# A change to a kernel

A Trainium2 kernel in Tile for eight cores. Each change is traced through the code before it is run; then its result is given, and at the end why.

## The inputs

From the reference program:

~~~python
D_MODEL = 1024
BATCH = 1
SEQ = 256
DEPTH = 2
N_A = DEPTH // 2
PLE_DIM = 256
NORM_EPS = 1e-6
L2_EPS = 1e-6
GDN_QK_HEADS = 8
GDN_V_HEADS = 16
GDN_HEAD_DIM = 128
GDN_CONV = 4
GDN_CHUNK = 64
GDN_QK_W = GDN_QK_HEADS * GDN_HEAD_DIM
GDN_V_W = GDN_V_HEADS * GDN_HEAD_DIM
GDN_CONV_W = 2 * GDN_QK_W + GDN_V_W
GDN_IN_W = GDN_CONV_W + GDN_V_W + 2 * GDN_V_HEADS
NSA_HEADS = 16
NSA_GROUPS = 4
NSA_HEAD_DIM = 64
NSA_REP = NSA_HEADS // NSA_GROUPS
CMP_BLOCK = 32
CMP_STRIDE = 16
CMP_HIDDEN = 256
SEL_BLOCK = 64
SEL_TOPK = 16
WINDOW = 512
Q_BLOCK = 128
FORCED_SCORE = 1e4
NSA_Q_W = NSA_HEADS * NSA_HEAD_DIM
NSA_QG_W = NSA_Q_W + 3 * NSA_HEADS
NSA_KV_W = 6 * NSA_GROUPS * NSA_HEAD_DIM
FFN_HIDDEN = ((8 * D_MODEL + 3 * 256 - 1) // (3 * 256)) * 256
kernel_name = "yoco_gdn_nsa_hybrid"
_drawn_inputs = setup_float32
def setup_float32(seed: int = 0) -> dict:
    key = jax.random.key(0)
    ks = jax.random.split(key, 24)
    f32 = jnp.float32
    n_b = DEPTH - N_A
    def nrm(k, shape, fan_in):
        return jax.random.normal(k, shape, f32) * (fan_in ** -0.5)
    def gain(k, shape):
        return 1.0 + 0.05 * jax.random.normal(k, shape, f32)
    dt = jnp.exp(jax.random.uniform(ks[10], (N_A, GDN_V_HEADS), f32, math.log(1e-3), math.log(1e-1)))
    return {
        "x": jax.random.normal(ks[0], (BATCH, SEQ, D_MODEL), f32),
        "p": jax.random.normal(ks[1], (DEPTH, BATCH, SEQ, PLE_DIM), f32),
        "mix_pre_norm": gain(ks[2], (DEPTH, D_MODEL)),
        "mix_post_norm": gain(ks[3], (DEPTH, D_MODEL)),
        "ffn_pre_norm": gain(ks[4], (DEPTH, D_MODEL)),
        "ffn_post_norm": gain(ks[5], (DEPTH, D_MODEL)),
        "gdn_w_in": nrm(ks[6], (N_A, D_MODEL, GDN_IN_W), D_MODEL),
        "gdn_conv_w": nrm(ks[7], (N_A, GDN_CONV, GDN_CONV_W), GDN_CONV),
        "gdn_a_log": jnp.log(jax.random.uniform(ks[8], (N_A, GDN_V_HEADS), f32, 1.0, 16.0)),
        "gdn_dt_bias": dt + jnp.log(-jnp.expm1(-dt)),
        "gdn_o_norm": gain(ks[9], (N_A, GDN_HEAD_DIM)),
        "gdn_w_out": nrm(ks[11], (N_A, GDN_V_W, D_MODEL), GDN_V_W),
        "kv_norm": gain(ks[12], (D_MODEL,)),
        "kv_w": nrm(ks[13], (D_MODEL, NSA_KV_W), D_MODEL),
        "cmp_pos": 0.1 * jax.random.normal(ks[14], (2, CMP_BLOCK, NSA_HEAD_DIM), f32),
        "cmp_w1": nrm(ks[15], (2, CMP_BLOCK * NSA_HEAD_DIM, CMP_HIDDEN), CMP_BLOCK * NSA_HEAD_DIM),
        "cmp_w2": nrm(ks[16], (2, CMP_HIDDEN, NSA_HEAD_DIM), CMP_HIDDEN),
        "nsa_w_qg": nrm(ks[17], (n_b, D_MODEL, NSA_QG_W), D_MODEL),
        "nsa_w_o": nrm(ks[18], (n_b, NSA_Q_W, D_MODEL), NSA_Q_W),
        "ffn_w_in": nrm(ks[19], (DEPTH, D_MODEL, 2 * FFN_HIDDEN), D_MODEL),
        "ffn_w_out": nrm(ks[20], (DEPTH, FFN_HIDDEN, D_MODEL), FFN_HIDDEN),
        "ple_w_in": nrm(ks[21], (DEPTH, PLE_DIM, D_MODEL), PLE_DIM),
        "ple_w_gate": nrm(ks[22], (DEPTH, D_MODEL, D_MODEL), D_MODEL),
    }
def setup_float32(seed=0):
    import zlib
    import numpy as np
    out = dict(_drawn_inputs(seed))
    spreads = {}
    factors = {}
    for name, (base, spread) in spreads.items():
        noise = np.random.default_rng([zlib.crc32(name.encode()), seed]).standard_normal(out[name].shape)
        drawn = base * np.exp(spread * noise) if base else spread * noise
        out[name] = __import__('jax').numpy.asarray(drawn.astype(out[name].dtype))
    for name, factor in factors.items():
        out[name] = (out[name] * factor).astype(out[name].dtype)
    return out
def setup_inputs():
    return {k: jnp.asarray(v).astype(jnp.bfloat16) for k, v in setup_float32(0).items()}
~~~

## The kernel

This version passes the check below. Parts that the changes do not touch are left out, as marked.

~~~python
import math
from concourse import mybir
import concourse.bass as bass
F32 = mybir.dt.float32
BF = mybir.dt.bfloat16
AF = mybir.ActivationFunctionType
OP = mybir.AluOpType
AX = mybir.AxisListType
EIGHT = ("core_a", "core_b", "hbm")
LNEXP = "natural_log_exp_and_others"
SILU = "silu_and_others"
NEG = -1.0e30
# ... lines 13 to 19 left out
def kernel(tc, ins, outs):
# ... lines 21 to 28 left out
    ):
        def ps(name, dt=F32, tag="bank"):
            return PP.tile([128, 512 if dt == F32 else 1024], dt, name=name, tag=tag, bufs=5 if tag == "bank" else 1) if tag != "h2" else wbank
        def sb(shape, dt, name):
            return S.tile(shape, dt, name=name)
        def mm(o, l, r, start=True, stop=True):
            nc.tensor.matmul(o, lhsT=l, rhs=r, start=start, stop=stop)
        def tt(eng, o, a, b, op):
            eng.tensor_tensor(out=o, in0=a, in1=b, op=op)
        def ts(o, a, s1, op0, s2=None, op1=OP.bypass, eng=None):
            (eng or nc.vector).tensor_scalar(o, a, s1, s2, op0, op1)
        V, A, G, T = nc.vector, nc.scalar, nc.gpsimd, nc.tensor
# ... lines 41 to 43 left out
        def warm(n):
            for _ in range(n):
                mm(wbank[:], wsrc[:, 0:128], wsrc[:])
# ... lines 47 to 67 left out
        wqkv = W.tile([128, 8, 512], BF, name="wqkv", tag="wqkv")
# ... lines 69 to 79 left out
        wgo = W.tile([128, 2, 1024], BF, name="wgo")
        load(wgo[:], ins["gdn_w_out"][0].rearrange("(h p) n -> p h n", p=128))
        def load_ffn(i, gate=None):
            fi = ins["ffn_w_in"][i].rearrange("(k p) n -> p k n", p=128)
            wg_ = W.tile([128, 8, 352], BF, name=f"wg{i}", tag="wg")
            if gate is not None:
                V.tensor_copy(wg_[0:1, 0, 0:1], gate)
            wu_ = W.tile([128, 8, 352], BF, name=f"wu{i}", tag="wu")
            for k in (0, 4):
                load(wg_[:, k : k + 4, :], fi[:, k : k + 4, bass.ds(pid * 352, 352)])
                load(wu_[:, k : k + 4, :], fi[:, k : k + 4, bass.ds(pid * 352 + 2816, 352)])
            wo_ = W.tile([128, 3, 1024], BF, name=f"wfo{i}", tag="wfo")
            fo = ins["ffn_w_out"][i]
            load(wo_[:, 0:2, :], fo[0:256, :].rearrange("(t p) n -> p t n", p=128))
            load(wo_[0:96, 2, :], fo[256:352, :])
            return wg_, wu_, wo_
        def load_ple(i):
            pi_ = W.tile([128, 2, 1024], BF, name=f"wpi{i}", tag="wpi")
            load(pi_[:], ins["ple_w_in"][i].rearrange("(k p) n -> p k n", p=128))
            pg_ = W.tile([128, 8, 1024], BF, name=f"wpg{i}", tag="wpg")
            src = ins["ple_w_gate"][i].rearrange("(k p) n -> p k n", p=128)
            for k in range(0, 8, 2):
                load(pg_[:, k : k + 2, :], src[:, k : k + 2, :])
            return pi_, pg_
# ... lines 104 to 107 left out
        wkv = W.tile([128, 8, 6, 64], BF, name="wkv")
# ... lines 109 to 111 left out
        ffn_w = [load_ffn(0), None]
        ple_w = [load_ple(0), None]
        w1 = W.tile([128, 2, 16, 256], BF, name="w1")
        w2k = W.tile([128, 2, 2, 64], BF, name="w2k")
        w2v = W.tile([128, 2, 64], BF, name="w2v")
# ... lines 117 to 127 left out
        G.affine_select(out=identf[:], in_=identf[:], pattern=[[1, 128]], compare_op=OP.is_equal, fill=0.0, base=0, channel_multiplier=-1)
        ident = sb([128, 128], BF, "ident")
# ... lines 130 to 132 left out
        G.affine_select(out=U[:], in_=U[:], pattern=[[1, 128]], compare_op=OP.is_ge, fill=0.0, base=0, channel_multiplier=-1)
        gload(rowsV[8:9, :], ins["gdn_o_norm"][:, :])
        ald = W.tile([128, 2, 2], BF, name="ald")
# ... lines 136 to 149 left out
        one1 = sb([128, 1], F32, "one1")
        V.memset(one1[:], 1.0)
# ... lines 152 to 159 left out
        G.affine_select(out=mstr[:], in_=mstr[:], pattern=[[1, 128]], compare_op=OP.is_gt, fill=NEG, base=0, channel_multiplier=-1)
        def masks(ss):
            for s in ss:
                nb = 64 // s
                mv = lvl_half(s)[:, :, 1, :]
                G.affine_select(out=mv, in_=mv, pattern=[[-2 * s, nb], [0, s]], compare_op=OP.is_ge, fill=0.0, base=0, channel_multiplier=1)
                G.affine_select(out=mv, in_=mv, pattern=[[2 * s, nb], [0, s]], compare_op=OP.is_ge, fill=0.0, base=s - 1, channel_multiplier=-1)
        masks((1,))
        rt = ps("rt", BF)
        warm(5)
        T.transpose(rt[:, 0:8], rowsG[:], ident[0:8, 0:8])
# ... lines 171 to 174 left out
        junk = S.tile([128, 2, 1024], BF, name="xn", tag="diagP")
        rsx = sb([128, 2], F32, "rsx")
        for t in range(2):
            A.activation(junk[:, t, :], x_sb[:, t, :], AF.Square, accum_out=ssx[:, t : t + 1])
        A.activation(rsx[:], ssx[:], AF.Ln, bias=epst[:], scale=1.0 / 1024)
        A.activation(rsx[:], rsx[:], AF.Exp, scale=-0.5)
        for t in range(2):
            for kh in range(2):
                xp = ps(f"xp{t}{kh}", BF)
                for k in range(4):
                    c0 = (4 * kh + k) * 128
                    T.transpose(xp[:, k * 128 : k * 128 + 128], x_sb[:, t, c0 : c0 + 128], ident[:])
                ks_ = slice(4 * kh, 4 * kh + 4)
                tt(V, xT[:, ks_, t * 128 : t * 128 + 128], xp[:, 0:512].rearrange("p (k c) -> p k c", k=4), g0[:, ks_].unsqueeze(2).to_broadcast([128, 4, 128]), OP.mult)
        warm(2)
        rt2 = ps("rt2", BF)
        T.transpose(rt2[:, 0:8], rowsA[:], ident[0:8, 0:8])
        colsA = sb([128, 32], F32, "colsA")
        A.copy(colsA[:, 0:8], rt2[:, 0:8])
        cols = sb([128, 96], F32, "cols")
        onorm = colsA[:, 16:17]
        def gain(which, i):
            if which == 0:
                return cols[:, 0:8] if i else g0[:]
            b = 8 + 16 * (which - 1) + 8 * i
            return cols[:, b : b + 8]
        diag = S.tile([128, 4, 4, 128], BF, name="diag", tag="diagP")
        cbase = {0: (0, 1), 1: (4, 1), 2: (8, 2), 3: (9, 2)}
        def make_diag(tl, eng):
            b0, st_ = cbase[tl]
            c_ = colsA[:, b0 : b0 + 3 * st_ + 1 : st_]
            tt(eng, diag[:, tl], ident[:].unsqueeze(1).to_broadcast([128, 4, 128]), c_.unsqueeze(2).to_broadcast([128, 4, 128]), OP.mult)
        pc = S.tile([128, 4, 260], BF, name="pc", tag="sh1")
        V.memset(pc[:, :, 0:4], 0.0)
        silqk = S.tile([128, 2, 256], BF, name="silqk", tag="sh3")
# ... lines 210 to 223 left out
        def e_neg(o, src):
            A.activation(o, src, AF.Exp, scale=-1.0)
        def ln1(o):
            A.activation(o, o, AF.Ln, bias=one1[:])
        dgx = sb([128, 2, 128], F32, "dgx")
        for t in range(2):
            G.tensor_scalar(dgx[:, t, :], identf[:], rsx[:, t : t + 1], 1.0, OP.mult, OP.mult)
# ... lines 231 to 239 left out
        A.copy(rB[:], rbp[:, 0:256])
        ea = sb([128, 2], F32, "ea")
        A.activation(ea[:], ald[:, 0, :], AF.Exp)
# ... lines 243 to 247 left out
        T.transpose(rtv[:, 0:9], rowsV[:], ident[0:9, 0:9])
# ... lines 249 to 253 left out
        for t in range(2):
            ts(yy[:, 0, t], bv[:, 0, t], rsx[:, t : t + 1], OP.mult, -1.0, OP.mult)
            V.scalar_tensor_tensor(out=yy[:, 1, t], in0=bv[:, 1, t], scalar=rsx[:, t : t + 1], in1=ald[:, 1, :], op0=OP.mult, op1=OP.add)
        ya = sb([128, 8], F32, "ya")
        yf = yy[:].rearrange("p k t h -> p (k t h)")
        V.scalar_tensor_tensor(out=ya[:], in0=yf, scalar=-1.0, in1=yf, op0=OP.mult, op1=OP.max)
        V.tensor_copy(colsA[:, 8:17], rtv[:, 0:9])
        make_diag(3, V)
        make_diag(2, G)
        masks((16, 32, 64))
        make_diag(0, G)
        rowsB = W.tile([96, 128], BF, name="rowsB")
        gload(rowsB[0:8, :], ins["mix_pre_norm"][1:2].rearrange("i (k c) -> (i k) c", c=128))
        for i, n in enumerate(["mix_post_norm", "ffn_pre_norm", "ffn_post_norm"]):
# ... lines 268 to 271 left out
        e_neg(ek, ck_[:, 0:256])
        e_neg(ya[:], ya[:])
        ln1(ek)
        ln1(ya[:])
        e_neg(ek, ek)
        sp = sb([128, 2, 4], F32, "sp")
        V.scalar_tensor_tensor(out=sp[:].rearrange("p a b -> p (a b)"), in0=yf, scalar=0.0, in1=ya[:], op0=OP.max, op1=OP.add)
        gt = sb([128, 2, 2], F32, "gt")
        V.scalar_tensor_tensor(out=gt[:], in0=sp[:, 1, :].rearrange("p (t h) -> p t h", t=2), scalar=-1.0, in1=ea[:].unsqueeze(1).to_broadcast([128, 2, 2]), op0=OP.mult, op1=OP.mult)
# ... lines 281 to 284 left out
        def cumulated(o, i, stop):
            for j in range(2):
                mm(o, g2[:, j, i : i + 1].to_broadcast([128, 128]), U[:], False, stop and j == 1)
# ... lines 288 to 294 left out
        gb = ps("gb", tag="h1")
        mm(gb[:].rearrange("p (i c) -> p i c", i=4), ident[:], mstr[:].unsqueeze(1).to_broadcast([128, 4, 128]), True, False)
# ... lines 297 to 310 left out
        V.scalar_tensor_tensor(out=bias1[:], in0=gcum, scalar=-1.0, in1=sp[:, 0, :], op0=OP.mult, op1=OP.subtract)
        bias10 = sb([128, 2], F32, "bias10")
        tt(V, bias10[:], bias1[:, 0:2], glast[:, 0:2], OP.add)
        scaled(3, pj3[:, 0:256])
        cv_ = ps("cv", tag="h0")
# ... lines 316 to 320 left out
        A.activation(rqk[:, 256:512], nk[:, 0:256], AF.Ln, bias=epst[:])
        A.activation(rqk[:, 256:512], rqk[:, 256:512], AF.Exp, scale=-0.5)
        beta = sb([128, 4], F32, "beta")
        DTb = sb([128, 4, 128], BF, "DTb")
        for i in range(4):
            A.activation(DTb[:, i, :], gb[:, i * 128 : i * 128 + 128], AF.Exp, bias=bias1[:, i : i + 1])
        e_neg(beta[:], sp[:, 0, :])
# ... lines 328 to 333 left out
        for h in range(2):
            for j in range(2):
                mm(ge[:, h * 128 : h * 128 + 128], g2[:, j, 2 + h : 3 + h].to_broadcast([128, 128]), U[:], j == 0, j == 1)
        mm(ge[:, 256:384], kT[:, 0:128], kT[:, 128:256])
        ev = sig_buf("ev")
        DX = S.tile([128, 4, 128], BF, name="DX", tag="sh2")
# ... lines 340 to 343 left out
        def two(ap):
            return ap.unsqueeze(1).to_broadcast([128, 2, 128])
# ... lines 346 to 348 left out
        for n in range(2):
# ... lines 350 to 355 left out
            mm(dp[:, 0:256].rearrange("p (h c) -> p h c", h=2), ident[:], two(ident[:]), True, False)
            for h in range(2):
                mm(dp[:, h * 128 : h * 128 + 128], ts_[:, h, :], ident[:], False, h == 1)
            if n == 0:
                for h in range(2):
                    A.activation(E10[:, h, :], ge[:, h * 128 : h * 128 + 128], AF.Exp, bias=bias10[:, h : h + 1])
            d_ = S.tile([128, 2, 128], BF, name=f"D{n}", tag=f"D{n}")
            A.copy(d_[:].rearrange("p a b -> p (a b)"), dp[:, 0:256])
            D[n] = d_
            tt(V, a0[:, 2 * n : 2 * n + 2, :], an, two(lvl[2][:]), OP.mult)
            if n == 0:
                e_neg(ev[:], cv_[:])
        ln1(ev[:])
        e_neg(ev[:], ev[:])
        for n in range(2):
            TT[n] = S.tile([128, 2, 128], BF, name=f"DTr{n}", tag=f"DTr{n}")
            tt(V, TT[n][:], tr[n][:], two(ident[:]), OP.add)
        A10 = sb([128, 2, 128], BF, "A10")
        tt(V, A10[:], two(ge[:, 256:384]), E10[:], OP.mult)
        ATs = {0: a0}
        def masked(L, eng):
            a_ = S.tile([128, 4, 128], BF, name="ATs", tag="ATs", bufs=3)
            tt(eng, a_[:], AT[:], lvl[levels[L]][:].unsqueeze(1).to_broadcast([128, 4, 128]), OP.mult)
            ATs[L] = a_
        masked(1, G)
        masked(2, G)
        def half(ap, s, e):
            return ap.rearrange("p h (b e r) -> p (h b) e r", e=2, r=s)[:, :, e, :]
        def compact(p_, s):
            return p_[:, 0:128].rearrange("p (c r) -> p c r", r=s)
        vtok = sb([128, 4, 128], BF, "vtok")
        PT0 = sb([128, 2, 2, 128], BF, "PT0")
        PT1 = sb([128, 2, 128], BF, "PT1")
        kqs = sb([128, 384], BF, "kqs")
        zg = sb([128, 512], F32, "zg")
        zs = zg[:].rearrange("p (h c) -> p h c", h=2)
        held = {}
# ... lines 393 to 403 stand in the diff
                tt(G, wvv[:, :, i_, :], wkv[:, :, j, :], kvg.unsqueeze(2).to_broadcast([128, 8, 64]), OP.mult)
            q8 = sb([128, 8], F32, "q8")
            G.tensor_scalar(q8[:], gain(0, 1), 0.125, 1.0, OP.mult, OP.mult)
            tt(G, wqg[:, :, 0:128], wqg[:, :, 0:128], q8[:].unsqueeze(2).to_broadcast([128, 8, 128]), OP.mult)
            tt(G, wqg[:, :, 128:134], wqg[:, :, 128:134], gain(0, 1).unsqueeze(2).to_broadcast([128, 8, 6]), OP.mult)
        zq = iter([(h, k) for h in range(2) for k in range(8)])
        def project_z_some(n):
            for _ in range(n):
                h, k = next(zq)
                mm(held["pz", h][:, 0:256], wz[:, k, h * 128 : h * 128 + 128], xT[:, k, :], k == 0, k == 7)
        def conv_part(o, tl, j0, j1):
            for j in range(j0, j1):
                mm(o, diag[:, tl, j, :], pc[:, tl, 1 + j : 257 + j], j == 0, j == 3)
        def tok_major(n):
            if n == 0:
                held["tkp"] = ps("tkp", BF, tag="h1")
            for h in range(2 if n < 2 else 0):
                o_ = (n * 2 + h) * 128
                T.transpose(held["tkp"][:, o_ : o_ + 128], silv[:, h, n * 128 : n * 128 + 128], ident[:])
            if n == 2:
                T.transpose(held["tkp"][:, 512:608], rowsB[:], ident[0:96, 0:96])
        def vtok_copy(n):
            A.copy(vtok[:, 2 * n : 2 * n + 2, :].rearrange("p a b -> p (a b)"), held["tkp"][:, 256 * n : 256 * n + 256])
        def pj0(k0, k1):
            if k0 == 0:
                held["pj0"] = ps("pj0", tag="h2")
            project(held["pj0"][:, 0:256], 0, k0, k1)
        def conv_q(j0, j1):
            if j0 == 0:
                held["cq"] = ps("cq", tag="h0")
            conv_part(held["cq"][:, 0:256], 0, j0, j1)
        def eq1():
            held["eq"] = sig_buf("eq")[:, 0:256]
            e_neg(held["eq"], held["cq"][:, 0:256])
        def silq():
            tt(V, silqk[:, 0, :], held["cq"][:, 0:256], held["eq"], OP.mult)
        def start_z0():
            held["pz", 0] = ps("pz0", tag="h2")
        def start_z1():
            held["pz", 1] = ps("pz1", tag="h1")
# ... lines 444 to 450 left out
        def zscale(h):
            tt(V, zs[:, h], held["pz", h][:, 0:256], rB[:], OP.mult)
        def ez(f, h):
            if "ez" not in held:
                held["ez"] = sig_buf("ez")
            e_ = held["ez"][:, h * 256 : h * 256 + 256]
            if f == 0:
                e_neg(e_, zg[:, h * 256 : h * 256 + 256])
            elif f == 1:
                ln1(e_)
            else:
                e_neg(e_, e_)
        def zscale(h):
            tt(V, zs[:, h], held["pz", h][:, 0:256], rB[:], OP.mult)
        def ez(f, h):
            if "ez" not in held:
                held["ez"] = sig_buf("ez")
            e_ = held["ez"][:, h * 256 : h * 256 + 256]
            if f == 0:
                e_neg(e_, zg[:, h * 256 : h * 256 + 256])
            elif f == 1:
                ln1(e_)
            else:
                e_neg(e_, e_)
# ... lines 475 to 490 left out
        ACT_A = {
# ... lines 492 to 495 left out
            4: lambda: e_neg(held["eq"], held["eq"]),
            5: lambda: (A.activation(sqk[:, 0, :], silqk[:, 0, :], AF.Square), ez(0, 0)),
        }
        ACT_B = {
# ... lines 500 to 502 left out
            3: lambda: ln1(held["eq"]),
# ... lines 504 to 506 left out
        DVE_F = {
            0: none,
            1: lambda: tt(V, silv[:].rearrange("p a b -> p (a b)"), cv_[:], ev[:], OP.mult),
            2: lambda: scaled(0, held["pj0"][:, 0:256]),
            3: none,
            4: lambda: V.tensor_copy(cols[:], held["tkp"][:, 512:608]),
            5: lambda: (silq(), zscale(0)),
        }
        def norm_q():
            held["nq"] = nq = ps("nq", tag="h0")
            mm(nq[:, 0:256], ones[:], sqk[:, 0, :])
        def lv_p1(n, L):
# ... lines 519 to 524 left out
            held["Y", n] = y_
        def lv_p3(n, L):
            s = levels[L]
            p_ = ps("p3")
            mm(compact(p_, s), ident[:], half(D[n][:], s, 0), True, False)
            for h in range(2):
                mm(p_[:, h * 64 : h * 64 + 64], TT[n][:, h, :], held["Y", n][:, h * 64 : h * 64 + 64], False, h == 1)
            A.copy(half(D[n][:], s, 0), compact(p_, s))
        def lv_pT(n, L):
            s = levels[L]
            p_ = ps("pT")
            for h in range(2):
                mm(p_[:, h * 64 : h * 64 + 64].rearrange("p (c r) -> p c r", r=s), D[n][:, h, :], half(ident[:].unsqueeze(1), s, 1))
            (V.tensor_copy if n else A.copy)(half(TT[n][:], s, 1), compact(p_, s))
        for L in range(6):
# ... lines 540 to 545 left out
            if L in (1, 2, 3):
                masked(L + 2, G)
# ... lines 548 to 554 left out
        tt(G, DX[:], ident[:].unsqueeze(1).to_broadcast([128, 4, 128]), beta[:].unsqueeze(2).to_broadcast([128, 4, 128]), OP.mult)
        tt(G, DX[:], DX[:], DTb[:], OP.add)
        xo = W.tile([32, 1024], BF, name="xo")
        gload(xo[:], x[bass.ds(gpid * 32, 32), :])
        pr = W.tile([64, 256], BF, name="pr")
        gload(pr[:], ins["p"].rearrange("i b t c -> (i b t) c"))
        cm = sb([128, 256], BF, "cm")
        G.memset(cm[:], 0.0)
        G.affine_select(out=cm[:, 128:256], in_=cm[:, 128:256], pattern=[[-1, 128]], compare_op=OP.is_ge, fill=NEG, base=0, channel_multiplier=1)
        cc_m = sb([128, 2, 16], BF, "cc_m")
        G.memset(cc_m[:], 0.0)
        for t in range(2):
            G.affine_select(out=cc_m[:, t, :], in_=cc_m[:, t, :], pattern=[[-16, 16]], compare_op=OP.is_ge, fill=NEG, base=128 * t - 31, channel_multiplier=1)
        cvalid = sb([128, 1], F32, "cvalid")
        G.memset(cvalid[:], 1.0)
        G.affine_select(out=cvalid[:], in_=cvalid[:], pattern=[[0, 1]], compare_op=OP.is_ge, fill=0.0, base=-31, channel_multiplier=1)
# ... lines 571 to 575 left out
        A.activation(rqk[:, 0:256], held["nq"][:, 0:256], AF.Ln, bias=epst[:])
        lv_p3(1, 5)
        warm(1)
        V.tensor_copy(y0s[:, 0, :], y0[0][:, 0:128])
        A.copy(y0s[:, 1, :], y0[1][:, 0:128])
        A.activation(rqk[:, 0:256], rqk[:, 0:256], AF.Exp, scale=-0.5, bias=lndk[:])
# ... lines 582 to 585 left out
        warm(1)
        tt(V, qT, silqk[:, 0, :], rqk[:, 0:256], OP.mult)
        kq = ps("kq", tag="h0")
# ... lines 589 to 591 left out
        A.copy(kqs[:], kq[:, 0:384])
# ... lines 593 to 598 left out
        warm(1)
# ... lines 600 to 608 left out
        for h in range(2):
            tt(G, zg[:, h * 256 : h * 256 + 256], zg[:, h * 256 : h * 256 + 256], held["ez"][:, h * 256 : h * 256 + 256], OP.mult)
        osq = sb([128, 512], BF, "osq")
        ogz = sb([128, 512], F32, "ogz")
        og = sb([128, 2, 256], BF, "og")
# ... lines 614 to 620 left out
        warm(1)
        hs_ = [slice(0, 256), slice(256, 512)]
# ... lines 623 to 628 left out
        warm(4)
        for h in range(2):
            A.activation(ro[:, hs_[h]], on_[h][:, 0:256], AF.Ln, bias=epst[:])
        for h in range(2):
            A.activation(ro[:, hs_[h]], ro[:, hs_[h]], AF.Exp, scale=-0.5)
        for h in range(2):
            tt(V, og[:, h, :], ogz[:, hs_[h]], ro[:, hs_[h]], OP.mult)
        def xbuf(n, shape=(128, 8, 256)):
            return W.tile(list(shape), BF, name=n)
        rbuf = [xbuf(f"rx{i}") for i in range(7)]
        rout = W.tile([128, 8, 256], BF, name="rout")
        with tc.collective(replica_groups=[list(range(8))], shared_outs=[b[:] for b in rbuf] + [rout[:]], sems=12) as cc:
            rhalf = {i: [rbuf[i][:, 0:4, :].rearrange("p a f -> p (a f)").rearrange("p (s f) -> p s f", s=8), rbuf[i][:, 4:8, :].rearrange("p a f -> p (a f)").rearrange("p (s f) -> p s f", s=8)] for i in (0, 2, 4, 6)}
            hsem = {i: [cc.sems[i], cc.sems[8 + i // 2]] for i in (0, 2, 4, 6)}
            def ag(i, send, during=None):
                if during is not None:
                    during()
                warm(11 - 5 * (during is not None))
                inc = cc.remote_dma_broadcast_einops(rbuf[i][:], send[:], remote_sem=cc.sems[i], repeat="R P F -> S P R F")
                cc.wait_inc(cc.sems[i], 16, acquire=[rbuf[i][:]])
                return rbuf[i]
            h0 = sb([128, 8, 32], F32, "h0")
            pT = sb([128, 2, 64], BF, "pT")
            def own_rows():
                xop = ps("xop", BF)
                for k in range(8):
                    T.transpose(xop[:, k * 32 : k * 32 + 32], xo[:, k * 128 : k * 128 + 128], ident[0:32, 0:32])
                A.copy(h0[:], xop[:, 0:256].rearrange("p (k c) -> p k c", k=8))
                pp_ = ps("ppT", BF)
                for k in range(2):
                    T.transpose(pp_[:, k * 64 : k * 64 + 64], pr[:, k * 128 : k * 128 + 128], ident[0:64, 0:64])
                A.copy(pT[:], pp_[:, 0:128].rearrange("p (k c) -> p k c", k=2))
            def out_proj(i, kparts, table=None, during=None):
                for hf in range(2):
                    send = S.tile([128, 8, 4, 32], BF, name=f"send{hf}", tag=f"send{hf}")
                    pos = [ps("po0"), ps("po1")]
                    order = [(j, c2) for j in range(len(kparts) - 1) for c2 in range(2)]
                    order += [(len(kparts) - 1, c2) for c2 in range(2)]
                    for j, c2 in order:
                        for c in range(2):
                            m = 4 * hf + 2 * c2 + c
                            w_, mv_ = kparts[j]
                            mm(pos[c2][:, c * 256 : c * 256 + 256], w_[:, m * 128 : m * 128 + 128], mv_, j == 0 and c == 0, j == len(kparts) - 1 and c == 1)
                    for c2 in range(2):
                        po = pos[c2]
                        dstv = send[:, :, 2 * c2 : 2 * c2 + 2, :].rearrange("p s c t -> p c s t")
                        srcv = po[:].rearrange("p (c s t) -> p c s t", c=2, s=8)
                        if c2 % 2:
                            A.copy(dstv, srcv)
                        else:
                            V.tensor_copy(dstv, srcv)
                    cc.remote_dma_broadcast_einops(rhalf[i][hf], send[:].rearrange("p s c t -> p s (c t)"), remote_sem=hsem[i][hf], rearrange="R P S F -> S P R F")
                if table is not None:
                    A.preload_act_table_set(table)
                if during is not None:
                    during()
                else:
                    warm(9)
                acc = ps("acc")
                for hf in range(2):
                    cc.wait_inc(hsem[i][hf], 16, acquire=[rhalf[i][hf]])
                    for j in range(8):
                        mm(acc[:, hf * 128 : hf * 128 + 128], ident[:], rhalf[i][hf][:, j, :], j == 0, j == 7)
                return acc
            def rstd_of(sq, name):
# ... lines 694 to 697 left out
                A.activation(r[:], st[:, 0:32], AF.Ln, bias=epst[:])
                A.activation(r[:], r[:], AF.Exp, scale=-0.5)
                return r[:].unsqueeze(1).to_broadcast([128, 8, 32])
            def gb8(g):
                return g.unsqueeze(2).to_broadcast([128, 8, 32])
            def v3(ap):
                return ap.rearrange("p (k t) -> p k t", k=8)
            def post_norm(acc, g, name):
                sq = S.tile([128, 256], BF, name="sq", tag="sq", bufs=4)
                A.activation(sq[:], acc[:, 0:256], AF.Square)
                mg = S.tile([128, 8, 32], BF, name="mg", tag="mg", bufs=2)
                tt(V, mg[:], v3(acc[:, 0:256]), gb8(g), OP.mult)
                return mg, rstd_of(sq, name + "r")
            def add_scaled(mg, r, h, name):
# ... lines 712 to 714 left out
                tt(V, hn[:], mr[:], h[:], OP.add)
                return hn
            def post_norm_add(acc, g, h, name):
                mg, r = post_norm(acc, g, name)
                warm(6)
                return add_scaled(mg, r, h, name)
            def pre_norm(h, g, name):
                sq = S.tile([128, 256], BF, name="sq", tag="sq", bufs=4)
                if g is None:
# ... lines 724 to 726 left out
                if g is not None:
# ... lines 728 to 735 left out
            def ffn(i, ei, nT, during=None):
                wg_, wu_, wo_ = ffn_w[i]
                act = S.tile([128, 3, 256], BF, name="act", tag="act", bufs=2)
                nv = nT[:].rearrange("p r (k t) -> p r k t", k=8)
                for m in range(3):
                    sz = 128 if m < 2 else 96
                    pg = ps("pg")
                    for half, w_ in enumerate((wg_, wu_)):
# ... lines 744 to 748 left out
                acc = out_proj(ei, [(wo_[0:(128 if m < 2 else 96), m, :], act[0:(128 if m < 2 else 96), m, :]) for m in range(3)], LNEXP, during)
                return acc
            ppT = [None, None]
            def make_ppT(i):
                pi_ = ple_w[i][0]
# ... lines 754 to 758 left out
                ts(pt_[:], pb[:, 0:256], 0.5, OP.mult)
                ppT[i] = pt_
            def gate_logits(i, src):
                pg_ = ple_w[i][1]
# ... lines 763 to 768 left out
            def ple_of_residual(i, hb):
                def run():
                    pg = gate_logits(i, hb)
                    z1[i] = S.tile([128, 256], F32, name=f"z1{i}", tag="z1")
                    A.copy(z1[i][:], pg[:, 0:256])
                return run
            def ffn_out_and_ple(i, acc, h, name, last=False):
                mg, r = post_norm(acc, gain(3, i), name)
                z2 = gate_logits(i, mg)
                warm(9)
                A.preload_act_table_set(SILU)
                h2 = add_scaled(mg, r, h, name + "a")
                lg = S.tile([128, 8, 32], F32, name="lg", tag="lg")
                tt(V, lg[:], v3(z2[:, 0:256]), r, OP.mult)
                lgf = lg[:].rearrange("p k t -> p (k t)")
                tt(V, lgf, lgf, z1[i][:], OP.add)
                A.activation(lgf, lgf, AF.Tanh, scale=0.5)
                if not last:
                    A.preload_act_table_set(LNEXP)
                V.scalar_tensor_tensor(out=lgf, in0=lgf, scalar=1.0, in1=ppT[i][:], op0=OP.add, op1=OP.mult)
                h3 = sb([128, 8, 32], BF if last else F32, name)
                tt(V, h3[:], lg[:], h2[:], OP.add)
                return h3
            def bf_copy(h):
# ... lines 793 to 819 stand in the diff
            def r8(ap):
                return ap.rearrange("p (r t) -> p r t", r=8)
# ... lines 822 to 849 stand in the diff
                    lt = hk[:, k, t * 128 : t * 128 + 128]
                    mm(pgt[:, t * 8 : t * 8 + 6], lt, wqg[:, k, 128:134], k == 0, k == 7)
# ... lines 852 to 982 stand in the diff
            h4 = post_norm_add(acc, gain(1, 1), h3, "h4")
            hb4 = bf_copy(h4)
            n4 = pre_norm(h4, gain(2, 1), "n4")
            A.preload_act_table_set(SILU)
            nT = ag(5, n4[:].rearrange("p k t -> p (k t)"))
            acc = ffn(1, 6, nT, during=ple_of_residual(1, hb4))
            h6b = ffn_out_and_ple(1, acc, h4, "h6", last=True)
            po = ps("pout", BF)
            for k in range(8):
                q4 = 32 * (k // 2)
                T.transpose(po[q4 : q4 + 32, (k % 2) * 128 : (k % 2) * 128 + 128], h6b[:, k, :], ident[:])
            so = sb([128, 256], BF, "so")
            V.tensor_copy(so[:], po[:, 0:256])
            cc.remote_dma_broadcast_einops(rout[:], so[:], remote_sem=cc.sems[7], repeat="R t f -> S t R f")
            cc.wait_inc(cc.sems[7], 16, acquire=[rout[:]])
        ov = out[0].rearrange("(r t) (q f) -> q t r f", t=32, q=4)
        for q in range(4):
            (nc.scalar if q % 2 else nc.sync).dma_start(out=ov[q], in_=rout[32 * q : 32 * q + 32, :, :])
~~~

## The check

Each version is built for the chip and then run in the instruction-level simulator with its race detector on. The run must end, and the outputs must be finite and agree with the reference within bounds. A version can fail by a data race, a semaphore race, a deadlock, NaN or inf, wrong values, a read of memory that it has not written, or a refusal by the build. The simulator fills memory that was never written with NaN and refuses most reads of bytes that still belong to an earlier tile. Tile gives a tile its slot at its first write; tiles of one tag take their slots in the order in which the code first writes them, while other ready work may be reordered; a deadlock over slots is found when the kernel is built. The race detector takes semaphore waits and drains, with what follows from them, as order. Queue order serves between TensorE's matmuls and transposes, except in the row-tile case below; on another engine it does not order a compute instruction's write after an earlier compute instruction's read, whatever the distance. It also counts as data races, when nothing orders them, two engines on one PSUM bank and 32-partition quadrant, reads included; two matmuls from different row tiles of one tiling mode into one bank and quadrant; and two Pool instructions in which different Q7 cores both read or both write the same 16 partitions, the cores being counted from each operand's start partition. A wait on an engine's compute instruction covers its earlier compute instructions. Most reads of SBUF or PSUM bytes last written under another tensor's name are refused, padding included.

## Change 1, to the kernel above

~~~diff
--- before.py
+++ after.py
@@ -393,11 +393,9 @@
         kvg = cols[:, 56:64]
         def fold_keys(f0, f1):
             if f0 == 0:
-                held["wkd"] = W.tile([128, 8, 4, 128], BF, name="wkd", tag="wqkv")
-            for i_, j in enumerate((2, 4, 0, 1)):
-                for hf in range(2):
-                    if f0 <= 2 * i_ + hf < f1:
-                        tt(G, held["wkd"][:, :, i_, hf * 64 : hf * 64 + 64], wkv[:, :, j, :], kvg.unsqueeze(2).to_broadcast([128, 8, 64]), OP.mult)
+                held["wkd"] = W.tile([128, 8, 2, 2, 64], BF, name="wkd", tag="wqkv")
+            for i_, j in list(enumerate((2, 4, 0, 1)))[f0:f1]:
+                tt(G, held["wkd"][:, :, i_ // 2, i_ % 2, :], wkv[:, :, j, :], kvg.unsqueeze(2).to_broadcast([128, 8, 64]), OP.mult)
         def fold_rest():
             held["wvv"] = wvv = W.tile([128, 8, 2, 64], BF, name="wvv", tag="wz")
             for i_, j in enumerate((3, 5)):
@@ -793,27 +791,24 @@
                 hb = S.tile([128, 8, 32], BF, name="hb", tag="hb", bufs=2)
                 G.tensor_copy(hb[:], h[:])
                 return hb
-            acc = out_proj(0, [(wgo[:, h, :], og[:, h, :]) for h in range(2)], during=lambda: (fold_keys(0, 4), own_rows()))
+            acc = out_proj(0, [(wgo[:, h, :], og[:, h, :]) for h in range(2)], during=lambda: (fold_keys(0, 2), own_rows()))
             h1 = post_norm_add(acc, gain(1, 0), h0, "h1")
             hb1 = bf_copy(h1)
             n1 = pre_norm(h1, gain(2, 0), "n1")
             A.preload_act_table_set(SILU)
             nT = ag(1, n1[:].rearrange("p k t -> p (k t)"))
             load_nsa(nT[0:1, 0, 0:1])
-            fold_keys(4, 8)
+            fold_keys(2, 4)
             fold_rest()
             make_ppT(0)
             acc = ffn(0, 2, nT, during=ple_of_residual(0, hb1))
             h3 = ffn_out_and_ple(0, acc, h1, "h3")
             n3 = pre_norm(h3, None, "n3")
-            rawS = S.tile([128, 2, 288], BF, name="rawS", tag="sh4")
-            G.tensor_copy(rawS[:, :, 256:288:2], cols[:, 64:96].rearrange("p (j l) -> p j l", j=2))
-            qz = S.tile([128, 2, 256], BF, name="qz", tag="sh2")
-            G.memset(qz[:], 0.0)
-            vz = S.tile([128, 2, 2, 2, 128], BF, name="vz", tag="sh1")
-            G.memset(vz[:], 0.0)
-            vcz = sb([16, 2, 128], BF, "vcz")
-            G.memset(vcz[:], 0.0)
+            raw = [S.tile([128, 289], BF, name=f"raw{j}", tag=f"raw{j}") for j in range(2)]
+            for j in range(2):
+                G.tensor_copy(raw[j][:, 257:289:2], cols[:, 64 + 16 * j : 80 + 16 * j])
+            vt = S.tile([128, 2, 2, 64], BF, name="vt", tag="sh1")
+            vct = sb([16, 64], BF, "vct")
             PTs = S.tile([128, 2, 2, 384], BF, name="PTs", tag="sh0")
             hT = ag(3, n3[:].rearrange("p k t -> p (k t)"))
             hv = hT[:].rearrange("p r (k t) -> p r k t", k=8)
@@ -822,28 +817,97 @@
             hk = W.tile([128, 8, 256], BF, name="hk", tag="xsb_hk")
             for t in range(2):
                 G.tensor_copy(hk[:, :, t * 128 : t * 128 + 128].rearrange("p k (r t) -> p r k t", r=4), hv[:, 4 * t : 4 * t + 4, :, :])
-            kbr = S.tile([128, 2, 256], BF, name="kbr", tag="sh3")
+            kb = S.tile([128, 256], BF, name="kb", tag="sh3")
+            qb = [S.tile([128, 256], BF, name=f"qb{j}", tag=f"qb{j}") for j in range(2)]
+            lo, hi = slice(0, 64), slice(64, 128)
             def kproject(i_):
                 pk = ps(f"pk{i_}")
                 for k in range(8):
-                    mm(r8(pk[:, 0:256]), held["wkd"][:, k, i_, :], hv[:, :, k, :], k == 0, k == 7)
+                    mm(r8(pk[:, 0:256]), held["wkd"][:, k, i_].rearrange("p a b -> p (a b)"), hv[:, :, k, :], k == 0, k == 7)
                 return pk
-            for j in range(2):
-                pk = kproject(2 + j)
-                V.tensor_copy(rawS[0:64, j, 0:256], pk[0:64, 0:256])
-                A.copy(rawS[64:128, j, 0:255], pk[64:128, 1:256])
-                if j == 0:
-                    ffn_w[1] = load_ffn(1, pk[0:1, 0:1])
-                    ple_w[1] = load_ple(1)
+            pkr = kproject(1)
+            V.tensor_copy(raw[0][lo, 1:257], pkr[lo, 0:256])
+            A.copy(raw[1][hi, 0:256], pkr[hi, 0:256])
+            ffn_w[1] = load_ffn(1, pkr[0:1, 0:1])
+            ple_w[1] = load_ple(1)
             pq = ps("pq")
             for k in range(8):
                 mm(r8(pq[:, 0:256]), wqg[:, k, 0:128], hv[:, :, k, :], k == 0, k == 7)
-            V.tensor_copy(qz[0:64, 0, :], pq[0:64, 0:256])
-            A.copy(qz[64:128, 1, :], pq[64:128, 0:256])
-            pk0 = kproject(0)
-            V.tensor_copy(kbr[:, 0, :], pk0[:, 0:256])
-            pk1 = kproject(1)
-            A.copy(kbr[:, 1, :], pk1[:, 0:256])
+            V.tensor_copy(qb[0][:], pq[:, 0:256])
+            sw = ps("sw")
+            mm(sw[lo, 0:256], ident[hi, hi], raw[1][hi, 0:256])
+            mm(sw[hi, 0:255], ident[lo, lo], raw[0][lo, 2:257])
+            V.tensor_copy(raw[1][lo, 1:257], sw[lo, 0:256])
+            A.copy(raw[0][hi, 1:256], sw[hi, 0:255])
+            pk2 = kproject(0)
+            A.copy(kb[:], pk2[:, 0:256])
+            sq_ = ps("sq_")
+            mm(sq_[lo, 0:256], ident[hi, hi], qb[0][hi, :])
+            mm(sq_[hi, 0:256], ident[lo, lo], qb[0][lo, :])
+            V.tensor_copy(qb[1][:], sq_[:, 0:256])
+            hcb = sb([128, 4, 15], F32, "hcb")
+            he = sb([128, 4, 15], F32, "he")
+            hs = sb([128, 4, 15], BF, "hs")
+            posb = sb([128, 4], F32, "posb")
+            def cmp_hidden(j):
+                hc = ps(f"hc{j}")
+                for mt in range(2):
+                    for l in range(16):
+                        mm(hc[:, mt * 17 : mt * 17 + 17], w1[:, j, l, mt * 128 : mt * 128 + 128], raw[j][:, 1 + 2 * l : 2 * l + 258 : 16], l == 0, l == 15)
+                hcv = hc[:, 0:34].rearrange("p (a n) -> p a n", a=2)
+                V.tensor_copy(posb[:, 2 * j : 2 * j + 2], hcv[:, :, 16])
+                tt(V, hcb[:, 2 * j : 2 * j + 2], hcv[:, :, 0:15], posb[:, 2 * j : 2 * j + 2].unsqueeze(2).to_broadcast([128, 2, 15]), OP.add)
+            def he_(f, j):
+                e_ = he[:, 2 * j : 2 * j + 2]
+                if f == 0:
+                    e_neg(e_, hcb[:, 2 * j : 2 * j + 2])
+                elif f == 1:
+                    ln1(e_)
+                else:
+                    e_neg(e_, e_)
+            def hs_out(j):
+                tt(V, hs[:, 2 * j : 2 * j + 2], hcb[:, 2 * j : 2 * j + 2], he[:, 2 * j : 2 * j + 2], OP.mult)
+            cmp_hidden(0)
+            nmx = sb([128, 2, 2, 3], F32, "nmx")
+            sm = sb([128, 2, 2, 3], F32, "sm")
+            P_ = S.tile([128, 2, 2, 2, 256], BF, name="P", tag="diagP")
+            Pc = sb([128, 2, 2, 16], BF, "Pc")
+            cmb = cm[:, 128:256].unsqueeze(1).to_broadcast([128, 2, 128])
+            half_of = (lo, hi)
+            sc = {}
+            def scores1(b):
+                sc[b] = ps(f"sc1{b}")
+                o_ = sc[b][:].rearrange("p (h k) -> p h k", h=2)
+                for h in range(2):
+                    mm(o_[:, h, :], qb[h != b][half_of[b], 128:256], kb[half_of[b], :], h == 0, False)
+                mm(o_[:, :, 128:256], ident[:], cmb, False, True)
+                V.tensor_reduce(out=nmx[:, :, 1, 1 + b], in_=o_, axis=AX.X, op=OP.max, negate=True)
+            def spread1(h, b):
+                A.activation(P_[:, h, 1, b, :], sc[b][:, h * 256 : h * 256 + 256], AF.Exp, bias=nmx[:, h, 1, 1 + b : 2 + b], accum_out=sm[:, h, 1, 1 + b : 2 + b])
+            scores1(0)
+            he_(0, 0)
+            scores1(1)
+            he_(1, 0)
+            spread1(0, 0)
+            he_(2, 0)
+            spread1(1, 0)
+            hs_out(0)
+            sc0 = [ps("sc0", tag="h0"), ps("sc0b")]
+            def scores0(b):
+                o_ = sc0[b][:, 0:256].rearrange("p (h k) -> p h k", h=2)
+                for h in range(2):
+                    mm(o_[:, h, :], qb[h != b][half_of[b], 0:128], kb[half_of[b], 0:128], h == 0, False)
+                mm(o_, ident[:], cmb, False, True)
+                V.tensor_reduce(out=nmx[:, :, 0, 1 + b], in_=o_, axis=AX.X, op=OP.max, negate=True)
+            scores0(0)
+            scores0(1)
+            ck = ps("ck")
+            for mt in range(2):
+                mm(ck[:, 0:15], w2k[:, mt].rearrange("p a b -> p (a b)"), hs[:, mt, :], mt == 0, mt == 1)
+            kcT = sb([128, 15], BF, "kcT")
+            V.tensor_copy(kcT[:], ck[:, 0:15])
+            spread1(0, 1)
+            spread1(1, 1)
             pgt = ps("pgt")
             for t in range(2):
                 for k in range(8):
@@ -852,131 +916,87 @@
             gat = sb([128, 2, 2, 3], F32, "gat")
             gsig = gat[:].rearrange("p t h b -> p t (h b)")
             A.activation(gsig, pgt[:, 0:16].rearrange("p (t f) -> p t f", t=2)[:, :, 0:6], AF.Exp, scale=-1.0)
+            sc_c = ps("scc")
+            for h in range(2):
+                for t in range(2):
+                    o_ = (2 * h + t) * 16
+                    mm(sc_c[:, o_ : o_ + 15], ident[:], cc_m[:, t, 0:15], True, False)
+                    mm(sc_c[:, o_ : o_ + 15], qb[h][lo, t * 128 : t * 128 + 128], kcT[lo, :], False, True)
+            scv = sc_c[:, 0:64].rearrange("p (a n) -> p a n", a=4)
+            nmc = nmx[:].rearrange("p h t b -> p (h t) b")
+            cs = sb([128, 4, 15], F32, "cs")
+            V.tensor_reduce(out=nmc[:, :, 0], in_=scv[:, :, 0:15], axis=AX.X, op=OP.max, negate=True)
+            tt(V, cs[:], scv[:, :, 0:15], nmc[:, :, 0:1].to_broadcast([128, 4, 15]), OP.add)
+            pcv = Pc[:].rearrange("p h t n -> p (h t) n")[:, :, 0:15]
+            def spread0(h):
+                for b in range(2):
+                    A.activation(P_[:, h, 0, b, 0:128], sc0[b][:, h * 128 : h * 128 + 128], AF.Exp, bias=nmx[:, h, 0, 1 + b : 2 + b], accum_out=sm[:, h, 0, 1 + b : 2 + b])
+            spread0(0)
+            A.activation(pcv, cs[:], AF.Exp)
+            cmp_hidden(1)
+            pv = ps("pv", tag="h1")
+            for t in range(2):
+                for k in range(8):
+                    lt = hk[:, k, t * 128 : t * 128 + 128]
+                    mm(pv[:, t * 128 : t * 128 + 128], lt, held["wvv"][:, k].rearrange("p a b -> p (a b)"), k == 0, k == 7)
             ts(gsig, gsig, 1.0, OP.add)
             V.reciprocal(gsig, gsig)
             ts(gat[:, 0, :, 0], gat[:, 0, :, 0], cvalid[:], OP.mult)
             gath = gat[:].rearrange("p t h b -> p h t b")
-            nmx = sb([128, 2, 2, 3], F32, "nmx")
-            sm = sb([128, 2, 2, 3], F32, "sm")
-            P_ = S.tile([128, 2, 2, 2, 256], BF, name="P", tag="diagP")
-            Pc = sb([128, 2, 2, 16], BF, "Pc")
-            cmb = cm[:, 128:256].unsqueeze(1).to_broadcast([128, 2, 128])
-            for h in range(2):
-                sc = ps(f"sc1{h}")
-                o_ = sc[:].rearrange("p (b k) -> p b k", b=2)
-                mm(sc[:], qz[:, h, 128:256], kbr[:].rearrange("p b k -> p (b k)"), True, False)
-                mm(o_[:, :, 128:256], ident[:], cmb, False, True)
-                V.tensor_reduce(out=nmx[:, h, 1, 1:3], in_=o_, axis=AX.X, op=OP.max, negate=True)
-                for b in range(2):
-                    A.activation(P_[:, h, 1, b, :], o_[:, b, :], AF.Exp, bias=nmx[:, h, 1, 1 + b : 2 + b], accum_out=sm[:, h, 1, 1 + b : 2 + b])
-            sc0 = ps("sc0", tag="h0")
-            s0v = sc0[:].rearrange("p (h b k) -> p h b k", h=2, b=2)
-            for h in range(2):
-                mm(s0v[:, h], qz[:, h, 0:128], kbr[:, :, 0:128], True, False)
-                mm(s0v[:, h], ident[:], cmb, False, True)
-            V.tensor_reduce(out=nmx[:, :, 0, 1:3], in_=s0v, axis=AX.X, op=OP.max, negate=True)
-            def spread0(h):
-                for b in range(2):
-                    A.activation(P_[:, h, 0, b, 0:128], s0v[:, h, b, :], AF.Exp, bias=nmx[:, h, 0, 1 + b : 2 + b], accum_out=sm[:, h, 0, 1 + b : 2 + b])
-            spread0(0)
-            hc = ps("hc")
-            for j in range(2):
-                for mt in range(2):
-                    o_ = (2 * j + mt) * 17
-                    for l in range(16):
-                        mm(hc[:, o_ : o_ + 17], w1[:, j, l, mt * 128 : mt * 128 + 128], rawS[:, j, 2 * l : 2 * l + 257 : 16], l == 0, l == 15)
-            hcb = sb([128, 4, 15], F32, "hcb")
-            he = sb([128, 4, 15], F32, "he")
-            hs = sb([128, 4, 15], BF, "hs")
-            hcv = hc[:, 0:68].rearrange("p (a n) -> p a n", a=4)
-            posb = sb([128, 4], F32, "posb")
-            V.tensor_copy(posb[:], hcv[:, :, 16])
-            tt(V, hcb[:], hcv[:, :, 0:15], posb[:].unsqueeze(2).to_broadcast([128, 4, 15]), OP.add)
-            warm(2)
-            pv = ps("pv", tag="h1")
-            pvv = pv[:].rearrange("p (t f) -> p t f", t=2)
-            for t in range(2):
-                for k in range(8):
-                    lt = hk[:, k, t * 128 : t * 128 + 128]
-                    mm(pv[:, t * 256 : t * 256 + 128], lt, held["wvv"][:, k].rearrange("p a b -> p (a b)"), k == 0, k == 7)
-            A.activation(he[:], hcb[:], AF.Exp, scale=-1.0)
-            A.activation(he[:], he[:], AF.Ln, bias=one1[:])
-            A.activation(he[:], he[:], AF.Exp, scale=-1.0)
             spread0(1)
+            for f in range(3):
+                he_(f, 1)
             coef = sb([128, 2, 2, 3], F32, "coef")
             ptp = {}
             def coefs(h, b):
                 V.reciprocal(coef[:, h, :, b], sm[:, h, :, b])
                 tt(V, coef[:, h, :, b], coef[:, h, :, b], gath[:, h, :, b], OP.mult)
-            def dgc(h, t, b, eng):
+            def dgc(h, t, b):
                 dg = S.tile([128, 128], BF, name="dg", tag="dg", bufs=6)
-                if eng is G:
-                    G.tensor_scalar(dg[:], ident[:], coef[:, h, t, b : 1 + b], 1.0, OP.mult, OP.mult)
-                else:
-                    ts(dg[:], ident[:], coef[:, h, t, b : 1 + b], OP.mult)
+                ts(dg[:], ident[:], coef[:, h, t, b : 1 + b], OP.mult)
                 return dg
             def transposed(h):
                 coefs(h, slice(1, 3))
                 for b in (1, 2):
                     ptp[h, b - 1] = ps(f"ptp{h}{b}")
                     for t in range(2):
-                        dg = dgc(h, t, b, V)
+                        dg = dgc(h, t, b)
                         p_ = ptp[h, b - 1]
                         mm(p_[:, t * 128 : t * 128 + 128], P_[:, h, t, b - 1, 0:128], dg[:])
                         if t:
                             mm(p_[:, 256:384], P_[:, h, t, b - 1, 128:256], dg[:])
             av = ps("av", tag="h0")
             def valued(h):
+                o_ = av[half_of[h], 0:256]
                 for b in range(2):
-                    mm(av[:, 0:256], vz[:, 0, b, h, :], PTs[:, h, b, 0:256], h == 0 and b == 0, False)
-                    mm(av[:, 128:256], vz[:, 1, b, h, :], PTs[:, h, b, 256:384], False, False)
+                    mm(o_, vt[:, 0, b, :], PTs[:, h, b, 0:256], b == 0, False)
+                    mm(av[half_of[h], 128:256], vt[:, 1, b, :], PTs[:, h, b, 256:384], False, False)
             transposed(0)
-            tt(V, hs[:], hcb[:], he[:], OP.mult)
-            ck = ps("ck")
+            V.tensor_reduce(out=sm[:].rearrange("p h t b -> p (h t) b")[:, :, 0], in_=pcv, axis=AX.X, op=OP.add)
+            A.copy(PTs[:, 0, 0, :], ptp[0, 0][:, 0:384])
+            hs_out(1)
+            ckv = ps("ckv")
             for mt in range(2):
-                mm(ck[:, 0:15], w2k[:, mt].rearrange("p a b -> p (a b)"), hs[:, mt, :], mt == 0, mt == 1)
-            for mt in range(2):
-                mm(ck[0:15, 64:128], hs[:, 2 + mt, :], w2v[:, mt, :], mt == 0, mt == 1)
-            kcT = sb([128, 15], BF, "kcT")
-            V.tensor_copy(kcT[:], ck[:, 0:15])
-            A.copy(vz[:, :, :, 0, 0:64], pvv[:, :, 0:128].rearrange("p t (b d) -> p t b d", b=2))
-            A.copy(PTs[:, 0, 0, :], ptp[0, 0][:, 0:384])
+                mm(ckv[0:15, 0:64], hs[:, 2 + mt, :], w2v[:, mt, :], mt == 0, mt == 1)
+            V.tensor_copy(vt[:].rearrange("p t b d -> p (t b d)"), pv[:, 0:256])
             A.copy(PTs[:, 0, 1, :], ptp[0, 1][:, 0:384])
-            warm(1)
-            sc_c = ps("scc")
-            for h in range(2):
-                for t in range(2):
-                    o_ = (2 * h + t) * 16
-                    mm(sc_c[:, o_ : o_ + 15], ident[:], cc_m[:, t, 0:15], True, False)
-                    mm(sc_c[:, o_ : o_ + 15], qz[:, h, t * 128 : t * 128 + 128], kcT[:], False, True)
-            warm(1)
             transposed(1)
-            scv = sc_c[:, 0:64].rearrange("p (a n) -> p a n", a=4)
-            nmc = nmx[:].rearrange("p h t b -> p (h t) b")
-            cs = sb([128, 4, 15], F32, "cs")
-            V.tensor_reduce(out=nmc[:, :, 0], in_=scv[:, :, 0:15], axis=AX.X, op=OP.max, negate=True)
-            tt(V, cs[:], scv[:, :, 0:15], nmc[:, :, 0:1].to_broadcast([128, 4, 15]), OP.add)
-            pcv = Pc[:].rearrange("p h t n -> p (h t) n")[:, :, 0:15]
-            A.activation(pcv, cs[:], AF.Exp)
-            V.tensor_copy(vz[:, :, :, 1, 64:128], pvv[:, :, 0:128].rearrange("p t (b d) -> p t b d", b=2))
-            V.tensor_reduce(out=sm[:].rearrange("p h t b -> p (h t) b")[:, :, 0], in_=pcv, axis=AX.X, op=OP.add)
-            A.copy(PTs[:, 1, 0, :], ptp[1, 0][:, 0:384])
+            A.copy(vct[0:15, :], ckv[0:15, 0:64])
             for h in range(2):
                 coefs(h, slice(0, 1))
-            for h in range(2):
-                A.copy(vcz[0:15, h, h * 64 : h * 64 + 64], ck[0:15, 64:128])
+            A.copy(PTs[:, 1, 0, :], ptp[1, 0][:, 0:384])
             valued(0)
             ptc = ps("ptc")
             PTc = sb([16, 2, 256], BF, "PTc")
             for h in range(2):
                 for t in range(2):
-                    dg = dgc(h, t, 0, V)
+                    dg = dgc(h, t, 0)
                     mm(ptc[0:15, (2 * h + t) * 128 : (2 * h + t) * 128 + 128], Pc[:, h, t, 0:15], dg[:])
             V.tensor_copy(PTs[:, 1, 1, :], ptp[1, 1][:, 0:384])
             A.copy(PTc[0:15].rearrange("p h t -> p (h t)"), ptc[0:15, :])
             valued(1)
             for h in range(2):
-                mm(av[:, 0:256], vcz[0:15, h, :], PTc[0:15, h, :], False, h == 1)
+                mm(av[half_of[h], 0:256], vct[0:15, :], PTc[0:15, h, :], False, True)
             oa = sb([128, 256], BF, "oa")
             V.tensor_copy(oa[:], av[:, 0:256])
             acc = out_proj(4, [(wno[:], oa[:])], during=lambda: (make_ppT(1), warm(1)))
~~~

### Trace

1. Hunks, in order.
- `fold_keys`: `wkd` becomes [128,8,2,2,64] in tag `wqkv`, without the duplicated key halves.
- Calls become `fold_keys(0, 2)` and `fold_keys(2, 4)`.
- `rawS`, `qz`, `vz`, `vcz` and the Pool memsets of the last three go. `raw[0..1]` [128,289], `vt` (tag `sh1`) and `vct` come.
- `kbr` becomes `kb` (tag `sh3`); `qb[0..1]` come. PSUM tiles `pkr`, `sw`, `pk2`, `sq_` carry half swaps by identity.
- `cmp_hidden`, `he_`, `hs_out` split the compression MLP per j. Scores use K=64 row halves in `sc1{b}`, `sc0`, `sc0b`.
- Compressed scores, `pv`, transposes, `ckv` and `av` are reordered; `av` is written by halves; several `warm` calls go.

2. Key folding. Slice [0:2] gives (0,2),(1,4), and [2:4] gives (2,0),(3,1). Output `[:, :, i_ // 2, i_ % 2, :]` is [128,8,64], like `wkv[:, :, j, :]`. So pair 0 holds j=2 low, j=4 high; pair 1 holds j=0 low, j=1 high. `kproject(0)` and `kproject(1)` read whole pairs, each fully written by Pool under the same name. The tile takes 4096 bytes a partition where `wqkv` has 8192.

3. `raw` columns. Old layout: low half column c held token c, high half token c+1. The new reader takes `raw[j][:, 1 + 2 * l : 2 * l + 258 : 16]`: 17 columns, 1+2l+16n, so low column 1+t must be token t and high column 1+t token t+1.
- `raw[0][lo, 1:257]` takes `pkr[lo]`: correct. `sw[hi, 0:255]` takes `raw[0][lo, 2:257]`, tokens 1..255, and goes to `raw[0][hi, 1:256]`: column c is token c, as needed.
- `raw[1][hi, 0:256]` is token c at column c: correct. `sw[lo]` copies it, into `raw[1][lo, 1:257]`: token t at 1+t.
- Positions stand at 257:289:2, 16 columns; n=16 reads 257+2l, l=0..15, last 287 < 289.

4. Does a matmul read an unwritten column? All indices read are odd. l=0: 1,17,...,241,257. l=7, n=15: 255, written in both halves. l=8, n=15: 257, a position. l=15, n=15: 271, a position. Never written are `raw[1][lo, 0]`, the high column 256 and the even columns from 258 on; none is odd. No NaN reaches `hc`, and column n=15 is dropped by `hcv[:, :, 0:15]`.

5. Do the two `sw` matmuls collide? The first uses rows 64-127 and writes partitions 0-63; the second uses rows 0-63 and writes 64-127. They are different row tiles of one tiling mode in one bank, and could overlap. The check's race needs the same bank and quadrant; quadrants {0,1} and {2,3} are disjoint. The `first_mm` zero regions, which the Trainium skill limits to the written quadrants, are disjoint too. `sq_` has the same shape. The VectorE read of `sw[lo]` and ScalarE read of `sw[hi]` also lie in different quadrants.

6. Heads. `qb[0]` low is head 0, high is head 1; `sq_` swaps them into `qb[1]`. For b=0 the halves are `qb[0][lo]` for h=0 and `qb[1][lo]` for h=1. For b=1 they are `qb[1][hi]` (head 0) and `qb[0][hi]` (head 1). Keys `kb[lo]` are j=2 and `kb[hi]` j=4, matching old branches 0 and 1.

7. Row tiles inside a score bank. Within `sc[b]` both heads use `half_of[b]`, so one row tile; the mask through `ident` uses all 128 rows, another mode. `scores0(0)` and `scores0(1)` go to separate banks, `sc0` and `sc0b`. `scc` uses only `lo`. No bank and quadrant meets two row tiles of one mode.

8. Written bits. `scores1`: h=0 has start, clearing the bank over four quadrants and setting columns 0-255; h=1 has no start and finds clear bits at 256-511, so overwrites; the mask adds on [:, :, 128:256]. `scores0` does the same on 0:256. In `scc` each 15-column group starts with the mask and adds its score before the next start clears the bits; finished data stays. `pv` and `hc` finish one group before the next.

9. `av`. `valued(0)` starts on quadrants 0-1 with `vt[:, 0, 0, :]` (M=64), then adds key tile 1 at 128:256, then b=1. `valued(1)` starts on quadrants 2-3 only. The `vct` matmuls, K=15, add with start False on bits already set. Could the start of head 1 wipe head 0? Its zero region is the upper quadrants, so no. `vt` order (t b d) equals `pv` at t*128 + b*64 + d, and the copy precedes `valued`. `vct[0:15]` is fully written by `A.copy`; row 15 is never read.

10. Bank slots (tag `bank`, five). Order: pkr, pq, sw, pk2, sq_, hc0, sc10, sc11, sc0b, ck, pgt, scc, hc1, ptp01, ptp02, ckv, ptp11, ptp12, ptc. At `ck` the outstanding tiles with later reads are sc11 and sc0b; at `pgt` only sc0b; at `hc1` sc0b, released by `spread0(1)`. At `ckv`, ptp02 is still to be copied, and that copy needs nothing from later banks. At `ptc`: ptp12 alone remains, copied after `ptc` is written. Never more than five, so no cycle. `sc0` in `h0` is last read by `spread0(1)` before `av`; `pv` has `h1`.

11. `dg` has six slots. `transposed(0)` uses four, `transposed(1)` four, `ptc` four. Each is freed by matmuls whose banks are available by step 10, so VectorE's order finishes.

12. Compression. `hs_out(0)` follows `he_(0..2, 0)` and precedes `ck`; `hs_out(1)` precedes `ckv`. Slices 2j:2j+2 match `hs[:, mt]` and `hs[:, 2 + mt]`. `kcT[lo]` holds the 64 needed rows. `sm` column 0 is reduced after `pcv` and before `coefs(h, slice(0, 1))`; `gat` is finished before `transposed(0)`.

13. Operand legality. The odd-column bf16 starts are 2-byte aligned, which the Trainium skill allows for bf16 in SBUF. Each `tt` has at most one PSUM operand. In the changed lines Pool touches only `cols`, `raw` and weights in SBUF. SBUF growth is about 2.2 KiB of `raw` and `qb`, less 512 bytes of `vcz` and any relief in `sh2`/`sh4`; the total cannot be formed, as pool lines are left out.

14. Forecast: every traced value, slot and written bit holds. The riskiest access is the pair of `sw` matmuls from opposite row tiles in one bank; `mm(sw[lo, ...], ident[hi, hi], ...)` beside `mm(sw[hi, ...], ident[lo, lo], ...)` closes it through disjoint quadrants. The version should pass.

Verdict before the run: it passes the check (chance of passing: 82 in 100).

### Result

The version passed the check.

## Why change 1 passed

A near version failed with a data race:

~~~text
concourse.bass_interp.WorkerRaceCondition: Worker process crashed during simulation: 1 (exit code 1), 2 (exit code 1), 3 (exit code 1), 4 (exit code 1), 5 (exit code 1), 6 (exit code 1), 7 (exit code 1), 8 (exit code 1)
[cut]
~~~

From that version to this one (the hunks that bear on the fault; 2 others are left out):

~~~diff
--- before.py
+++ after.py
@@ -876,14 +876,13 @@
             half_of = (lo, hi)
             sc = {}
-            def scores1(h):
-                sc[h] = ps(f"sc1{h}")
-                o_ = sc[h][:].rearrange("p (b k) -> p b k", b=2)
-                for b in range(2):
-                    mm(o_[:, b, :], qb[h != b][half_of[b], 128:256], kb[half_of[b], :], b == 0, False)
+            def scores1(b):
+                sc[b] = ps(f"sc1{b}")
+                o_ = sc[b][:].rearrange("p (h k) -> p h k", h=2)
+                for h in range(2):
+                    mm(o_[:, h, :], qb[h != b][half_of[b], 128:256], kb[half_of[b], :], h == 0, False)
                 mm(o_[:, :, 128:256], ident[:], cmb, False, True)
-                V.tensor_reduce(out=nmx[:, h, 1, 1:3], in_=o_, axis=AX.X, op=OP.max, negate=True)
+                V.tensor_reduce(out=nmx[:, :, 1, 1 + b], in_=o_, axis=AX.X, op=OP.max, negate=True)
             def spread1(h, b):
-                o_ = sc[h][:].rearrange("p (b k) -> p b k", b=2)
-                A.activation(P_[:, h, 1, b, :], o_[:, b, :], AF.Exp, bias=nmx[:, h, 1, 1 + b : 2 + b], accum_out=sm[:, h, 1, 1 + b : 2 + b])
+                A.activation(P_[:, h, 1, b, :], sc[b][:, h * 256 : h * 256 + 256], AF.Exp, bias=nmx[:, h, 1, 1 + b : 2 + b], accum_out=sm[:, h, 1, 1 + b : 2 + b])
             scores1(0)
             he_(0, 0)
@@ -892,13 +891,15 @@
             spread1(0, 0)
             he_(2, 0)
-            spread1(0, 1)
+            spread1(1, 0)
             hs_out(0)
-            sc0 = ps("sc0", tag="h0")
-            s0v = sc0[:].rearrange("p (h b k) -> p h b k", h=2, b=2)
-            mm(s0v.rearrange("p h b k -> p (h b) k"), ident[:], cm[:, 128:256].unsqueeze(1).to_broadcast([128, 4, 128]), True, False)
-            for h in range(2):
-                for b in range(2):
-                    mm(s0v[:, h, b], qb[h != b][half_of[b], 0:128], kb[half_of[b], 0:128], False, h == 1 and b == 1)
-            V.tensor_reduce(out=nmx[:, :, 0, 1:3], in_=s0v, axis=AX.X, op=OP.max, negate=True)
+            sc0 = [ps("sc0", tag="h0"), ps("sc0b")]
+            def scores0(b):
+                o_ = sc0[b][:, 0:256].rearrange("p (h k) -> p h k", h=2)
+                for h in range(2):
+                    mm(o_[:, h, :], qb[h != b][half_of[b], 0:128], kb[half_of[b], 0:128], h == 0, False)
+                mm(o_, ident[:], cmb, False, True)
+                V.tensor_reduce(out=nmx[:, :, 0, 1 + b], in_=o_, axis=AX.X, op=OP.max, negate=True)
+            scores0(0)
+            scores0(1)
             ck = ps("ck")
             for mt in range(2):
@@ -921,5 +922,5 @@
                     o_ = (2 * h + t) * 16
                     mm(sc_c[:, o_ : o_ + 15], ident[:], cc_m[:, t, 0:15], True, False)
-                    mm(sc_c[:, o_ : o_ + 15], qb[0][half_of[h], t * 128 : t * 128 + 128], kcT[half_of[h], :], False, True)
+                    mm(sc_c[:, o_ : o_ + 15], qb[h][lo, t * 128 : t * 128 + 128], kcT[lo, :], False, True)
             scv = sc_c[:, 0:64].rearrange("p (a n) -> p a n", a=4)
             nmc = nmx[:].rearrange("p h t b -> p (h t) b")
~~~

The weakest place is the K=64 score matmuls. Their operands sit on partitions 0-63 (`lo`) or 64-127 (`hi`), hence two row tiles, while each output covers all 128 partitions, four quadrants. The rule comes from the check and the Trainium skill's PSUM page: different row tiles of one mode may not write one bank and quadrant together, and TensorE queue order does not serve there.

The passing `scores1(b)` loops over heads with `half_of[b]` fixed, so each `sc[b]` bank sees one row half. `sc0` is split into two banks, and `scc` uses `qb[h][lo, ...]` with `kcT[lo, :]` only. The `sw` and `sq_` pairs do use opposite row halves in one bank, but write `lo` and `hi` partitions, so their quadrants are disjoint.

The near version put branches side by side: `for b in range(2): mm(o_[:, b, :], qb[h != b][half_of[b], 128:256], ...)` wrote one bank from `lo`, then `hi`, over the same quadrants. Its `sc0` did likewise; its `scc` also used both halves, with a full-row mask matmul between. Its run ended in `WorkerRaceCondition`. The message names no pair; the first `sc1` pair is likely. On trn2 the skill records error 1004 for such writes at four or more columns. This pair's chip behaviour: not run.

The trace in hindsight. The forecast was right. Step 7 decided it: "Within `sc[b]` both heads use `half_of[b]`, so one row tile"; step 5 closed the `sw` and `sq_` pairs by quadrant.

Step 4 is false in its list, "Never written are `raw[1][lo, 0]`, the high column 256 and the even columns from 258 on": column 0 of `raw[0]` is also unwritten in both halves, since its writes start at column 1. It is even, so the odd-index argument stands. Step 1 is false where it says that `pkr`, `sw`, `pk2` and `sq_` carry half swaps by identity: only `sw` and `sq_` do, while `pkr` and `pk2` hold projections from `kproject`; no later step rests on it.

The pass settles the SBUF total left open in step 13, whose lines are left out. Step 12's `kcT[lo]` contents rest on the left-out `w2k` load.

To carry over. When a matmul is cut to half the contraction rows, check for each PSUM bank and 32-partition quadrant that all its matmuls of that tiling mode start on the same row half. Opposite halves need separate banks, disjoint output quadrants, or a wait or an explicit drain between them.
